# A change to a kernel

A Trainium2 kernel in Tile for eight cores. Each change is traced through the code before it is run; then its result is given, and at the end why.

## The inputs

From the reference program:

~~~python
D_MODEL = 2048
BATCH = 1
SEQ = 256
DEPTH = 2
SB_HEADS = 8
SB_HEAD_DIM = 128
SB_WIDTH = SB_HEADS * SB_HEAD_DIM
QUERY_BLOCK = 128
SSM_WIDTH = D_MODEL // 4
SSM_GROUP = 16
SSM_GROUPS = SSM_WIDTH // SSM_GROUP
SSM_STATE = 64
SCAN_CHUNK = 128
DT_MIN = 1e-3
DT_MAX = 1e-1
MEM_TOKENS = 256
MEM_HEADS = 4
MEM_HEAD_DIM = 128
MEM_WIDTH = MEM_HEADS * MEM_HEAD_DIM
N_BRANCHES = 3
IN_WIDTH = 3 * SB_WIDTH + SSM_WIDTH + MEM_WIDTH + N_BRANCHES * D_MODEL
D_FF = ((8 * D_MODEL + 3 * 256 - 1) // (3 * 256)) * 256
DN_ALPHA = (2 * DEPTH) ** 0.25
DN_BETA = (8 * DEPTH) ** -0.25
LN_EPS = 1e-5
kernel_name = "hybrid_sb_s5_mem_deepnorm"
~~~

The reference program's inputs, by name, type and shape, before any split over the cores:

~~~text
x: bfloat16 [1, 256, 2048]
mem: bfloat16 [1, 256, 2048]
w_in: bfloat16 [2, 2048, 10240]
b_in: bfloat16 [2, 10240]
sb_w_out: bfloat16 [2, 1024, 2048]
ssm_lambda_re: bfloat16 [2, 32, 64]
ssm_lambda_im: bfloat16 [2, 32, 64]
ssm_log_dt: bfloat16 [2, 32]
ssm_b_re: bfloat16 [2, 32, 64, 16]
ssm_b_im: bfloat16 [2, 32, 64, 16]
ssm_c_re: bfloat16 [2, 32, 16, 64]
ssm_c_im: bfloat16 [2, 32, 16, 64]
ssm_d: bfloat16 [2, 512]
ssm_w_glu: bfloat16 [2, 512, 1024]
ssm_w_out: bfloat16 [2, 512, 2048]
mem_w_kv: bfloat16 [2, 2048, 1024]
mem_w_out: bfloat16 [2, 512, 2048]
w_o: bfloat16 [2, 2048, 2048]
ln1_g: bfloat16 [2, 2048]
ln1_b: bfloat16 [2, 2048]
ffn_w_gate_up: bfloat16 [2, 2048, 11264]
ffn_w_down: bfloat16 [2, 5632, 2048]
ln2_g: bfloat16 [2, 2048]
ln2_b: bfloat16 [2, 2048]
~~~

## The kernel

This version passes the check below. Parts that the changes do not touch are left out, as marked.

~~~python
from contextlib import ExitStack
import concourse.bass as bass
import concourse.tile as tile
from concourse import mybir
BF = mybir.dt.bfloat16
F32 = mybir.dt.float32
I32 = mybir.dt.int32
AL = mybir.AluOpType
AF = mybir.ActivationFunctionType
X = mybir.AxisListType.X
ALL = ("core_a", "core_b", "hbm")
GROUPS = [list(range(8))]
D = 2048
ALPHA = 4.0 ** 0.25
EPS = 1e-5
FF = 5632
FFC = 704
TWO_PI = 6.2831845
INV_2PI = 0.15915494309189535
MAGIC = 12582912.0
SCALE = 128.0 ** -0.5
def input_shard_spec():
# ... lines 23 to 38 left out
def kernel(tc, ins, outs):
    nc = tc.nc
    V, S, PE, G, SP = nc.vector, nc.scalar, nc.tensor, nc.gpsimd, nc.sync
# ... lines 42 to 44 left out
    half = pid // 4
    with (
        nc.allow_non_contiguous_dma(reason="small parameter loads"),
        tc.sbuf_pool(name="const", bufs=1) as cp,
        tc.sbuf_pool(name="wts", bufs=1) as wp,
        tc.sbuf_pool(name="act", bufs=1) as ap,
        tc.sbuf_pool(name="tmp", bufs=2) as tp,
        tc.psum_pool(name="acc", bufs=6) as pacc,
        tc.psum_pool(name="ptr", bufs=2) as ptr,
    ):
        ctx = ExitStack()
        EN = mybir.EngineType
        ctx.enter_context(tc.manual_schedule(engines={EN.PE}))
        bulk = []
        DEPTH = 3
        def load1(dst, src):
            i = SP.dma_start(out=dst, in_=src)
            if len(bulk) >= DEPTH:
                tc.add_manual_dep(
                    i.ins, bulk[-DEPTH].ins.name,
                    mybir.DependencyInfo(mybir.DependencyClass.Sync, mybir.DependencyReason.DATA),
                    reason="few loads in flight",
                )
            bulk.append(i)
        def load(dst, src, step=None):
            n = dst.shape[1]
            step = step or n
            for k in range(0, n, step):
                load1(dst[:, k:k + step], src[:, k:k + step])
        def exchange(dst, src, stream, **pattern):
            with tc.collective(replica_groups=GROUPS, shared_outs=[dst], sems=1, stream=stream) as cc:
                inc = cc.remote_dma_broadcast_einops(dst, src, remote_sem=cc.sems[0], **pattern)
                cc.wait_inc(cc.sems[0], inc, acquire=[dst])
        def acc(name="acc"):
            return pacc.tile([128, 512], F32, name=name, tag="acc")
        xnat = ap.tile([128, 4, D], BF, name="xnat", tag="hbuf")
        boot = wp.tile([128, 2, 4096], BF, name="boot", tag="wdn")
# ... lines 82 to 84 left out
        ident = cp.tile([128, 128], BF, name="ident")
# ... lines 86 to 88 left out
        mth = cp.tile([128, 128], F32, name="mth")
# ... lines 90 to 92 left out
        jvi = cp.tile([128, 42], I32, name="jvi")
        G.iota(jvi[:, 0:9], pattern=[[1, 9]], base=0, channel_multiplier=0)
        G.iota(jvi[:, 9:42], pattern=[[1, 33]], base=-1, channel_multiplier=0)
        jv = cp.tile([128, 42], F32, name="jv")
        V.tensor_copy(jv[:], jvi[:])
        same = cp.tile([128, 8, 16], F32, name="same")
# ... lines 99 to 105 left out
        nhalf = cp.tile([128, 1], F32, name="nhalf")
        V.memset(nhalf[:], -0.5)
        ones = cp.tile([128, 1], F32, name="ones")
        V.memset(ones[:], 1.0)
        W = [dict(), dict()]
        def win(l):
            return ins["w_in"][l].rearrange("(k p) e -> p k e", p=128)
        def load_u(l):
            t = W[l]["u"] = wp.tile([128, 16, 64], BF, name="wu", tag="wu")
            load(t[:], win(l)[:, :, bass.ds(pid * 64 + 3072, 64)])
        def load_qkv(l, which):
            if "qkv" not in W[l]:
                W[l]["qkv"] = wp.tile([128, 3, 16, 128], BF, name="wqkv", tag="wqkv")
            for t in which:
                load(W[l]["qkv"][:, t], win(l)[:, :, bass.ds(pid * 128 + 1024 * t, 128)], 8)
        def load_kv(l):
            t = W[l]["kv"] = wp.tile([128, 16, 128], BF, name="wkv", tag="wkv")
            load(t[:], ins["mem_w_kv"][l].rearrange("(p k) e -> p k e", k=16))
        def load_qm(l):
            t = W[l]["qm"] = wp.tile([128, 16, 128], BF, name="wqm", tag="wqm")
            load(t[:], win(l)[:, :, bass.ds(head * 128 + 3584, 128)], 8)
        def load_gate(l, b):
            t = W[l][f"g{b}"] = wp.tile([128, 16, 256], BF, name=f"wg{b}", tag=f"wg{b}")
            load(t[:], win(l)[:, :, bass.ds(pid * 256 + 4096 + 2048 * b, 256)], 4)
        def load_small(l):
            w = W[l]
            blk = ap.tile([128, 40, 256], BF, name="wsmall", tag="hbuf")
            w["glu"] = blk[0:64, 0:8, :]
            glu = ins["ssm_w_glu"][l].rearrange("(r p) e -> p r e", p=64)
            load(blk[0:64, 0:8, 0:128], glu[:, :, bass.ds(head * 128, 128)])
            load(blk[0:64, 0:8, 128:256], glu[:, :, bass.ds(head * 128 + 512, 128)])
            w["sb"] = blk[:, 8:16, :]
            load(w["sb"], ins["sb_w_out"][l].rearrange("(k p) e -> p k e", p=128), 4)
            w["mem"] = blk[:, 20:24, :]
            load(w["mem"], ins["mem_w_out"][l].rearrange("(k p) e -> p k e", p=128))
            w["ssm"] = blk[:, 16:20, :]
            load(w["ssm"], ins["ssm_w_out"][l].rearrange("(k p) e -> p k e", p=128))
            w["o"] = blk[:, 24:40, :].rearrange("p (j n) e -> p j (n e)", j=2)
            for j in range(2):
                for n in range(0, D, 1024):
                    load1(w["o"][:, j, n:n + 1024], ins["w_o"][l][j * 128:j * 128 + 128, n:n + 1024])
        def load_gu(l, blocks):
            src = ins["ffn_w_gate_up"][l].rearrange("(k p) e -> p k e", p=128)
            for b in blocks:
                if b < 2:
                    for i, n in enumerate(("gate", "up")):
                        t = W[l][f"{n}{b}"] = wp.tile([128, 16, 256], BF, name=f"w{n}{b}", tag=("wga", "wg")[b] + str(i))
                        load(t[:], src[:, :, bass.ds(pid * FFC + FF * i + 256 * b, 256)], 4)
                else:
                    t = W[l]["gu2"] = wp.tile([128, 16, 384], BF, name="wgu2", tag="wqkv")
                    for i in range(2):
                        load(t[:, :, 192 * i:192 * i + 192], src[:, :, bass.ds(pid * FFC + FF * i + 512, 192)], 4)
        def load_down(l):
            t = W[l]["down"] = wp.tile([128, 6, D], BF, name="wdown", tag="wdn")
            src = ins["ffn_w_down"][l]
            for i in range(5):
                for n in range(0, D, 1024):
                    load1(t[:, i, n:n + 1024], src[i * 128:i * 128 + 128, n:n + 1024])
            load1(t[0:64, 5, :], src[640:704, :])
        P = [dict(), dict()]
        srow = cp.tile([4, 2 * 128 + 2], BF, name="srow")
        brow = boot[0:4, 1, :].rearrange("p (i c) -> p i c", i=2)
        cn = cp.tile([64, 2, 2, 2, 64], BF, name="cn")
        prow = cp.tile([18, 256], BF, name="prow")
        col = cp.tile([128, 2, 18], F32, name="col")
        lnp = cp.tile([128, 4, 2, 256], BF, name="lnp")
        LN = ("ln1_g", "ln2_g", "ln1_b", "ln2_b")
        def load_ssm_params():
            for i, n in enumerate(("ssm_lambda_re", "ssm_lambda_im")):
                SP.dma_start(out=srow[:, i * 128:i * 128 + 128], in_=ins[n].rearrange("l (q g) p -> (l q) (g p)", q=2))
            SP.dma_start(out=srow[:, 256:258], in_=ins["ssm_log_dt"].rearrange("l (q g) -> (l q) g", q=2))
            for i, n in enumerate(("ssm_b_re", "ssm_b_im")):
                SP.dma_start(out=brow[:, i], in_=ins[n].rearrange("l (q g) p c -> (l q) (g p c)", q=2))
            for i, n in enumerate(("ssm_c_re", "ssm_c_im")):
                SP.dma_start(out=cn[:, i, :, 0, :], in_=ins[n].rearrange("l g c p -> (g c) l p"))
        def load_params():
            b_in = ins["b_in"]
            G.memset(prow[:], 0.0)
            row = lambda r, n: prow[2 * r:2 * r + 2, 0:n]
            G.dma_start(out=row(0, 64), in_=b_in[:, bass.ds(pid * 64 + 3072, 64)])
            G.dma_start(out=row(2, 128), in_=b_in[:, bass.ds(pid * 128 + 1024, 128)])
            G.dma_start(out=row(1, 128), in_=b_in[:, bass.ds(pid * 128, 128)])
            for b in range(3):
                G.dma_start(out=row(4 + b, 256), in_=b_in[:, bass.ds(pid * 256 + 4096 + 2048 * b, 256)])
            G.dma_start(out=row(3, 128), in_=b_in[:, bass.ds(head * 128 + 3584, 128)])
            G.dma_start(out=row(7, 64), in_=ins["ssm_d"][:, :])
            G.dma_start(out=row(8, 128), in_=b_in[:, bass.ds(pid * 128 + 2048, 128)])
        def load_ln():
            for i, n in enumerate(LN):
                for l in range(2):
                    src = ins[n][l].rearrange("(c f) -> c f", c=8).unsqueeze(1).to_broadcast([8, 16, 256])
                    G.dma_start(out=lnp[:, i, l, :], in_=src)
        def prep_params():
            t = ptr.tile([128, 1024], BF, name="prt", tag="tr")
            for j in range(2):
                PE.transpose(t[:, j * 18:j * 18 + 18], prow[:, j * 128:j * 128 + 128], ident[0:18, 0:18])
            V.tensor_copy(col[:].rearrange("p j r -> p (j r)"), t[:, 0:36])
            V.tensor_scalar(col[:, :, 8:14], col[:, :, 8:14], 0.5, None, AL.mult)
            c = lambda r, l, j=0, n=128: col[0:n, j, 2 * r + l:2 * r + l + 1]
            for l in range(2):
                P[l].update(b_u=c(0, l, n=64), b_q=c(1, l), b_k=c(2, l), b_qm=c(3, l), d=c(7, l, n=64), b_v=c(8, l),
                            b_g=[[c(4 + b, l, j) for j in range(2)] for b in range(3)])
        def prep_ln():
            G.tensor_scalar(lnp[:, 0:2], lnp[:, 0:2], 0.5, None, AL.mult)
            for l in range(2):
                for i, n in enumerate(LN):
                    P[l][n] = lnp[:, i, l]
        pw = cp.tile([128, 3, 4, 9], F32, name="pw")
        cs = cp.tile([128, 2, 4, 42], F32, name="cs")
        sinS = cp.tile([128, 2, 4, 33], F32, name="sinS")
        bb = cp.tile([128, 2, 4, 16], F32, name="bb")
        mg = cp.tile([128, 4, 9], F32, name="mg")
        shared = {"pf": "mt2", "wr": "mt1", "turns": "mt0", "tag": "me", "tbg": "gl_th", "tav": "gl_y", "tbv": "gl_y2",
                  "bd": "mt1"}
        f = lambda nm, shape, dt=F32: tp.tile(shape, dt, name=f"sp_{nm}", tag=shared.get(nm, f"sp_{nm}"), bufs=1)
        def prep_scalars():
# ... lines 222 to 224 left out
            t = ptr.tile([128, 1024], BF, name="srt", tag="tr")
            rows = [srow[:, 0:128], srow[:, 128:256], drow[:].rearrange("r g p -> r (g p)"), srow[:, 0:128]]
            rows += [brow[:, i, c::16] for i in range(2) for c in range(16)]
            for n, s in enumerate(rows):
                PE.transpose(t[:, 4 * n:4 * n + 4], s, ident[0:4, 0:4])
            pf = f("pf", [128, 4, 36])
            V.tensor_copy(pf[:].rearrange("p r n -> p n r"), t[:, 0:144].rearrange("p (n r) -> p n r", r=4))
            lre, lim = pf[:, :, 0:1], pf[:, :, 1:2]
            bre, bim = pf[:, :, 4:20], pf[:, :, 20:36]
            dt = f("dt", [128, 4, 1])
            S.activation(dt[:], pf[:, :, 2:3], AF.Exp)
            ar, tr, t8 = f("ar", [128, 4, 1]), f("tr", [128, 4, 1]), f("t8", [128, 4, 1])
            V.tensor_mul(tr[:], lim, dt[:])
            V.tensor_mul(ar[:], lre, dt[:])
            V.tensor_scalar(tr[:], tr[:], INV_2PI, None, AL.mult)
            def wrap(x):
                n = tp.tile([128, 4, 42], F32, name="sp_wr", tag="mt1", bufs=1)
                n = n[:, :, 0:x.shape[2]]
                V.tensor_scalar(n, x, MAGIC, None, AL.add)
                V.tensor_scalar(n, n, MAGIC, None, AL.subtract)
                V.tensor_sub(x, x, n)
# ... lines 246 to 289 left out
        def prep_tables(l):
            p = P[l]
            L = slice(2 * l, 2 * l + 2)
            p["cos"], p["sinS"] = cs[:, 0, L, 9:42], sinS[:, :, L, :]
            decay = cp.tile([128, 2, 2, 17], F32, name="decay", tag="s_decay")
# ... lines 295 to 298 left out
            sw = tp.tile([128, 2, 2, 8, 64], BF, name="sw", tag="part", bufs=1)
# ... lines 300 to 302 left out
            ck = cp.tile([128, 2, 2, 9, 64], BF, name="ck", tag="s_ck")
            G.memset(ck[:], 0.0)
            def cplx(E, nm, dst, n, xr, xi, ar_, ai_, op):
                ta, tb = f("ta" + nm, [128, 2, 9, 16]), f("tb" + nm, [128, 2, 9, 16])
                E.tensor_tensor(ta[:, :, 0:n], xr, ar_, AL.mult)
                E.tensor_tensor(tb[:, :, 0:n], xi, ai_, AL.mult)
                for g in range(2):
                    for q in range(2):
                        c0 = (2 * q + g) * 16
                        E.tensor_tensor(dst[g * 64:g * 64 + 64, q, :, c0:c0 + 16],
                                        ta[g * 64:g * 64 + 64, q, 0:n], tb[g * 64:g * 64 + 64, q, 0:n], op)
# ... lines 314 to 319 left out
            for r in range(2):
                ct = ptr.tile([128, 1024], BF, name="ct", tag="tr")
# ... lines 322 to 337 left out
            wt = cp.tile([128, 16, 128], BF, name="wt", tag="s_wt")
            for hh in range(2):
                tps = ptr.tile([128, 1024], BF, name="wtp", tag="tr")
# ... lines 341 to 354 left out
            kp = cp.tile([128, 4, 64], BF, name="kp", tag="s_kp")
# ... lines 356 to 359 left out
        def XT(xT, k):
            return xT[:, :, (k % 2) * 8 + k // 2, :]
        def transpose_x(h):
            xT = ap.tile([128, 8, 16, 16], BF, name=f"xT{h}", tag=f"xT{h}", bufs=2)
            for j, copy in enumerate((V.tensor_copy, S.copy)):
                t = ptr.tile([128, 1024], BF, name="xt", tag="tr")
                for c in range(8):
                    k = 2 * c + j
                    PE.transpose(t[:, c * 128:(c + 1) * 128], xnat[:, h, k * 128:(k + 1) * 128], ident[:])
                copy(xT[:, :, j * 8:j * 8 + 8, :].rearrange("p r c t -> p c r t"),
                     t[:].rearrange("p (c r t) -> p c r t", c=8, r=8))
            return xT
        def transpose_mem(h):
            for b, copy in enumerate((V.tensor_copy, S.copy)):
                t = ptr.tile([128, 1024], BF, name="xt", tag="tr")
                for i in range(8):
                    PE.transpose(t[:, i * 128:(i + 1) * 128], xnat[:, 2 + h, b * 8 + i::16], ident[:])
                copy(memT[:, b * 8:b * 8 + 8, h * 128:(h + 1) * 128], t[:].rearrange("p (a c) -> p a c", a=8))
        xa = [None, None]
        class MemKV:
            def __init__(s, l):
                s.l = l
            def mm(s):
                ps = acc("kvps")
                for k in range(16):
                    PE.matmul(ps[:, 0:256], W[s.l]["kv"][:, k, :], memT[:, k, :], start=k == 0, stop=k == 15)
                mine = ap.tile([128, 256], BF, name="kvm", tag="kvm")
                S.copy(mine[:], ps[:, 0:256])
                s.every = ap.tile([128, 8, 256], BF, name="kva", tag="sg1")
                exchange(s.every[:], mine[:], "kv", repeat="R p f -> S p R f")
            def sel(s):
                l = s.l
                sel = ap.tile([128, 2, 256], BF, name="kvs", tag="kvs")
                V.tensor_copy(sel[:, 0:1, :], s.every[:, bass.ds(head, 1), :])
                V.tensor_copy(sel[:, 1:2, :], s.every[:, bass.ds(head + 4, 1), :])
                km = cp.tile([128, 256], BF, name=f"km{l}")
                G.tensor_copy(km[:], sel[:, 0, :])
                vm = cp.tile([128, 2, 128], BF, name=f"vm{l}")
                t = ptr.tile([128, 1024], BF, name="vmt", tag="tr")
                for b in range(2):
                    PE.transpose(t[:, b * 128:(b + 1) * 128], sel[:, 1, b * 128:(b + 1) * 128], ident[:])
                S.copy(vm[:].rearrange("p a b -> p (a b)"), t[:, 0:256])
                P[l]["km"], P[l]["vm"] = km, vm
        class Layer:
            def __init__(s, l):
                s.l, s.w, s.p = l, W[l], P[l]
                s.kT = ap.tile([128, 256], BF, name="kT", tag="kT")
                s.vn = ap.tile([128, 2, 128], BF, name="vn", tag="vn")
                s.last = None
        class Mix:
            def __init__(s, L, h, xT):
                s.L, s.l, s.h, s.xT, s.p, s.w = L, L.l, h, xT, L.p, L.w
                s.out = ap.tile([128, 256], BF, name="mixo", tag=f"mixo{h}")
                s.gt = ap.tile([128, 3, 2, 128], BF, name="gt", tag=f"gt{h}")
            def t(s, nm, shape, dt=F32):
                return tp.tile(shape, dt, name=nm, tag=nm, bufs=1)
            def th(s, nm, shape, dt=F32):
                return tp.tile(shape, dt, name=nm, tag=f"{nm}{s.h}", bufs=1)
            def u(s):
                s.u2 = u2 = tp.tile([128, 128], BF, name="u2", tag=f"u2{s.h}", bufs=1)
                ups = acc("ups")
                for k in range(16):
                    PE.matmul(ups[0:64, 0:128], s.w["u"][:, k, :], XT(s.xT, k), start=k == 0, stop=k == 15)
                S.activation(u2[0:64, :], ups[0:64, 0:128], AF.Identity, bias=s.p["b_u"])
                S.activation(u2[64:128, 1:128], ups[0:64, 0:127], AF.Identity, bias=s.p["b_u"])
                V.memset(u2[64:128, 0:128:8], 0.0)
            def sps(s):
                u2, p, h = s.u2, s.p, s.h
                sps = acc("sps")
                for q in range(2):
                    for r in range(2):
                        for kk in range(4):
                            c0 = (r * 2 + q) * 16
                            PE.matmul(sps[:, c0:c0 + 16], p["wt"][:, (q * 2 + r) * 4 + kk, :], u2[:, 7 - 2 * kk::8],
                                      start=kk == 0, stop=kk == 3)
                rot = lambda a, i: a[:, :, 16 * h + i:16 * h + i + 16]
                cosb = lambda i: rot(p["cos"], i).unsqueeze(1).to_broadcast([128, 2, 2, 16])
                sin = lambda r, i: rot(p["sinS"][:, r], i)
                m1, m2 = s.t("ss_m1", [128, 2, 2, 17]), s.t("ss_m2", [128, 2, 2, 16])
                sx = s.t("ss_sx", [128, 2, 2, 16])
                gt = tp.tile([128, 2, 2, 17], F32, name="ss_g", tag="ss_g", bufs=2)
                S.copy(sx[:].rearrange("n r q j -> n (r q j)"), sps[:, 0:64])
                if h == 0:
                    V.memset(m1[:, :, :, 0:1], 0.0)
                else:
                    V.tensor_copy(m1[:, :, :, 0:1], s.L.last[:, :, :, 16:17])
                V.tensor_tensor(m1[:, :, :, 1:17], sx[:], cosb(1), AL.mult)
                for r in range(2):
                    V.tensor_mul(m2[:, r], sx[:, 1 - r], sin(r, 1))
                V.tensor_add(m1[:, :, :, 1:17], m1[:, :, :, 1:17], m2[:])
                fl = lambda t: t[:].rearrange("n r q j -> n (r q j)")
                V.tensor_tensor_scan(fl(gt), fl(p["decay"]), fl(m1), 0.0, AL.mult, AL.add)
                s.L.last = gt
                V.tensor_tensor(sx[:], gt[:, :, :, 0:16], cosb(0), AL.mult)
                for r in range(2):
                    V.tensor_mul(m2[:, r], gt[:, 1 - r, :, 0:16], sin(r, 0))
                s.hp = s.t("ss_hp", [128, 2, 2, 16], BF)
                V.tensor_sub(s.hp[:], sx[:], m2[:])
            def yps(s):
                u2, p, hp = s.u2, s.p, s.hp
                yps = acc("yps")
                yv = yps[0:64, 0:128].rearrange("n (j t) -> n j t", t=8)
                uv = u2[:].rearrange("n (j t) -> n j t", t=8)
                for kk in range(4):
                    k = 2 * kk
                    PE.matmul(yv[:, :, k:8], p["kp"][:, kk, :], uv[:, :, 0:8 - k], start=kk == 0, stop=False)
                for t in range(8):
                    for q in range(2):
                        for r in range(2):
                            PE.matmul(yv[:, :, t], p["ck"][:, q, r, t + 1, :], hp[:, r, q, :], start=False,
                                      stop=t == 7 and q == 1 and r == 1)
                y, y2, th = (s.t(f"gl_{n}", [64, 128]) for n in ("y", "y2", "th"))
                V.scalar_tensor_tensor(y[:], u2[0:64, :], p["d"], yps[0:64, 0:128], AL.mult, AL.add)
                V.tensor_mul(y2[:], y[:], y[:])
                V.tensor_scalar(y2[:], y2[:], 0.044715, 1.0, AL.mult, AL.add)
                V.tensor_mul(y2[:], y2[:], y[:])
                S.activation(th[:], y2[:], AF.Tanh, scale=0.7978845608028654)
                gm = ap.tile([64, 128], BF, name="gm", tag=f"gm{s.h}")
                V.scalar_tensor_tensor(gm[:], th[:], 1.0, y[:], AL.add, AL.mult)
                s.ga = ap.tile([64, 8, 128], BF, name="ga", tag=f"ga{s.h}")
                exchange(s.ga[:], gm[:], f"g{s.h}", repeat="R p f -> S p R f")
            def glu(s):
                w = s.w["glu"]
                gs = s.t("gs", [64, 8, 64], BF)
                V.tensor_copy(gs[:], s.ga[:, :, bass.ds(half * 64, 64)])
                pa, pb = acc("gpa"), acc("gpb")
                for dst, c0 in ((pb, 128), (pa, 0)):
                    for r in range(8):
                        PE.matmul(dst[:, 0:64], w[:, r, c0:c0 + 128], gs[:, r, :], start=r == 0, stop=r == 7)
                th = s.t("gth", [128, 64])
                S.activation(th[:], pb[:, 0:64], AF.Tanh, scale=0.25)
                V.scalar_tensor_tensor(s.out[:, 192:256], th[:], 1.0, pa[:, 0:64], AL.add, AL.mult)
            def send(s):
                s.all = ap.tile([128, 8, 256], BF, name="sg", tag=f"sg{s.h}")
                exchange(s.all[:], s.out[:], f"s{s.h}", repeat="R p f -> S p R f")
            def proj(s, t):
                ps = acc("qk")
                for k in range(16):
                    PE.matmul(ps[:, 0:128], s.w["qkv"][:, t, k, :], XT(s.xT, k), start=k == 0, stop=k == 15)
                return ps[:, 0:128]
            def k(s):
                S.activation(s.L.kT[:, s.h * 128:(s.h + 1) * 128], s.proj(1), AF.Identity, bias=s.p["b_k"])
            def q(s):
                s.qT = s.th("qT", [128, 128], BF)
                S.activation(s.qT[:], s.proj(0), AF.Identity, bias=s.p["b_q"])
            def v(s):
                s.vT = s.th("vT", [128, 128], BF)
                S.activation(s.vT[:], s.proj(2), AF.Identity, bias=s.p["b_v"])
            def vt(s):
                t = ptr.tile([128, 1024], BF, name="vt", tag="tr")
                PE.transpose(t[:, 0:128], s.vT[:], ident[:])
                S.copy(s.L.vn[:, s.h, :], t[:, 0:128])
            def z(s):
                n = 128 * (s.h + 1)
                zp = acc("zp")
                PE.matmul(zp[:, 0:n], s.qT[:], s.L.kT[:, 0:n], start=True, stop=True)
                a, pt = s.th("ath", [128, 256]), s.th("apt", [128, 258])
                S.activation(a[:, 0:n], zp[:, 0:n], AF.Tanh, scale=0.5 * SCALE)
                V.tensor_tensor(a[:, n - 128:n], a[:, n - 128:n], mth[:], AL.min)
                V.tensor_scalar(a[:, 0:n], a[:, 0:n], -0.5, 0.5, AL.mult, AL.add)
                V.memset(pt[:, n:n + 1], 1.0)
                V.tensor_tensor_scan(pt[:, 0:n][:, ::-1], a[:, 0:n][:, ::-1], ones[:].to_broadcast([128, n]), 1.0,
                                     AL.mult, AL.mult)
                s.wb = tp.tile([128, 256], BF, name="awb", tag=f"awb{s.h}", bufs=1)
                V.tensor_sub(s.wb[:, 0:n], pt[:, 1:n + 1], pt[:, 0:n])
            def awt(s):
                n = 128 * (s.h + 1)
                t = ptr.tile([128, 1024], BF, name="awt", tag="tr")
                for b in range(s.h + 1):
                    PE.transpose(t[:, b * 128:(b + 1) * 128], s.wb[:, b * 128:(b + 1) * 128], ident[:])
                s.wT = tp.tile([128, 256], BF, name="awT", tag=f"awT{s.h}", bufs=1)
                S.copy(s.wT[:, 0:n], t[:, 0:n])
            def sbp(s):
                ps = acc("sbp")
                for b in range(s.h + 1):
                    PE.matmul(ps[:, 0:128], s.L.vn[:, b, :], s.wT[:, b * 128:(b + 1) * 128], start=b == 0, stop=b == s.h)
                V.tensor_copy(s.out[:, 0:128], ps[:, 0:128])
            def xs(s):
                s.xsel = s.t("xs", [128, 4, 16, 16], BF)
                V.tensor_copy(s.xsel[:], s.xT[:, bass.ds(half * 4, 4), :, :])
            def qm(s):
                ps = acc("qmp")
                for k in range(16):
                    PE.matmul(ps[:, 0:64], s.w["qm"][:, k, :], XT(s.xsel, k), start=k == 0, stop=k == 15)
                s.qmT = s.th("qm", [128, 64], BF)
                S.activation(s.qmT[:], ps[:, 0:64], AF.Identity, bias=s.p["b_qm"])
            def smp(s):
                sp = acc("smp")
                PE.matmul(sp[0:64, 0:256], s.qmT[:], s.p["km"][:], start=True, stop=True)
                mx = tp.tile([64, 4], F32, name="mx", tag="mx")
                V.reduce_max(mx[:, 0:1], sp[0:64, 0:256], axis=X)
                V.tensor_scalar(mx[:, 1:2], mx[:, 0:1], -SCALE, None, AL.mult)
                e = s.t("me", [64, 256])
                S.activation(e[:], sp[0:64, 0:256], AF.Exp, bias=mx[:, 1:2], scale=SCALE, accum_out=mx[:, 2:3])
                V.reciprocal(mx[:, 3:4], mx[:, 2:3])
                s.pb = s.th("mpb", [64, 256], BF)
                V.tensor_scalar(s.pb[:], e[:], mx[:, 3:4], None, AL.mult)
            def mpt(s):
                t = ptr.tile([128, 1024], BF, name="mpt", tag="tr")
                for b in range(2):
                    PE.transpose(t[:, b * 64:(b + 1) * 64], s.pb[:, b * 128:(b + 1) * 128], ident[0:64, 0:64])
                s.pT = s.th("mpT", [128, 2, 64], BF)
                S.copy(s.pT[:].rearrange("p b t -> p (b t)"), t[:, 0:128])
            def mmp(s):
                ps = acc("mmp")
                for b in range(2):
                    PE.matmul(ps[:, 0:64], s.p["vm"][:, b, :], s.pT[:, b, :], start=b == 0, stop=b == 1)
                V.tensor_copy(s.out[:, 128:192], ps[:, 0:64])
            def g(s, b):
                ps = acc("gps")
                for j in range(2):
                    for k in range(16):
                        PE.matmul(ps[:, j * 128:(j + 1) * 128], s.w[f"g{b}"][:, k, j * 128:(j + 1) * 128], XT(s.xT, k),
                                  start=k == 0, stop=k == 15)
                for j in range(2):
                    S.activation(s.gt[:, b, j, :], ps[:, j * 128:(j + 1) * 128], AF.Tanh, scale=0.5, bias=s.p["b_g"][b][j])
            def br(s):
                w, all_ = s.w, s.all
                ps = [acc(f"br{b}") for b in range(3)]
                for b, wt, kn, rhs in (
                    (0, w["sb"], 8, lambda k: all_[:, k, 0:128]),
                    (2, w["mem"], 4, lambda k: all_[:, k::4, 128:192]),
                    (1, w["ssm"], 4, lambda k: all_[:, k::4, 192:256]),
                ):
                    for j in range(2):
                        for k in range(kn):
                            PE.matmul(ps[b][:, j * 128:(j + 1) * 128], wt[:, k, j * 128:(j + 1) * 128], rhs(k),
                                      start=k == 0, stop=k == kn - 1)
                m = [s.t(f"mt{b}", [128, 256]) for b in range(3)]
                gv = lambda b: s.gt[:, b].rearrange("p j t -> p (j t)")
                for b in (0, 2, 1):
                    V.scalar_tensor_tensor(m[b][:], gv(b), 1.0, ps[b][:, 0:256], AL.add, AL.mult)
                    if b == 2:
                        V.tensor_add(m[0][:], m[0][:], m[2][:])
                s.mm = ap.tile([128, 2, 128], BF, name="mrg", tag=f"mrg{s.h}")
                V.scalar_tensor_tensor(s.mm[:].rearrange("p j t -> p (j t)"), m[1][:], 0.25, m[0][:], AL.mult, AL.add)
            def wo(s):
                return Norm(s.L, 1, s.h).sums(lambda n: [(s.mm[:, j, :], s.w["o"][:, j, n]) for j in range(2)])
        class Norm:
            def __init__(s, L, which, h):
                s.L, s.l, s.n, s.h, s.p = L, L.l, which, h, L.p
            def sums(s, terms):
                part = tp.tile([128, D], BF, name="part", tag="part", bufs=1)
                for n in range(4):
                    c = slice(n * 512, n * 512 + 512)
                    ps = acc("pp")
                    t = terms(c)
                    for i, (a, b) in enumerate(t):
                        PE.matmul(ps[:], a, b, start=i == 0, stop=i == len(t) - 1)
                    (S.copy, V.tensor_copy)[n % 2](part[:, c], ps[:])
                s.recv = ap.tile([128, 8, 256], BF, name="recv", tag="recv")
                exchange(s.recv[:], part[:], f"p{s.h}", rearrange="R (S t) (c f) -> S (c t) R f", sizes={"c": 8})
                return s
            def reduce(s):
                h = s.h
                y = s.y = tp.tile([128, 256], F32, name="ly", tag=f"ly{h}", bufs=1)
                z = s.z = tp.tile([128, 256], F32, name="lz", tag=f"lz{h}", bufs=1)
                st = s.st = tp.tile([128, 2], F32, name="lst", tag=f"lst{h}", bufs=1)
                V.tensor_reduce(z[:], s.recv[:].rearrange("p r f -> p f r"), axis=X, op=AL.add)
                V.scalar_tensor_tensor(y[:], xa[h][:], 2.0 * ALPHA, z[:], AL.mult, AL.add, accum_out=st[:, 0:1])
                S.activation(z[:], y[:], AF.Square, accum_out=st[:, 1:2])
            def stats(s):
                h, st = s.h, s.st
                ps = acc("lps")
                PE.matmul(ps[:, 0:2], same[:].rearrange("p c t -> p (c t)"), st[:], start=True, stop=True)
                m = s.m = tp.tile([128, 8], F32, name="lm", tag=f"lm{h}", bufs=1)
                V.tensor_copy(m[:, 0:2], ps[:, 0:2])
                V.scalar_tensor_tensor(m[:, 2:3], m[:, 0:1], m[:, 0:1], m[:, 1:2], AL.mult, AL.subtract)
                V.tensor_scalar(m[:, 3:4], m[:, 2:3], -0.25, EPS, AL.mult, AL.add)
                G.tensor_tensor(m[:, 4:5], m[:, 3:4], nhalf[:], AL.pow)
            def apply(s):
                m, h, z = s.m, s.h, s.z
                V.tensor_scalar(z[:], s.y[:], m[:, 0:1], m[:, 4:5], AL.subtract, AL.mult)
                V.tensor_mul(z[:], z[:], s.p[f"ln{s.n}_g"])
                xo = ap.tile([128, 256], BF, name="lxo", tag="lxo")
                V.tensor_add(xo[:], z[:], s.p[f"ln{s.n}_b"])
                return xo
            def spread(s):
                xo, h = s.apply(), s.h
                t = ptr.tile([128, 1024], BF, name="lt", tag="tr")
                for j in range(2):
                    PE.transpose(t[:, j * 128:(j + 1) * 128], xo[:, j * 128:(j + 1) * 128], ident[:])
                xs = ap.tile([128, 256], BF, name="lxs", tag="lxs")
                V.tensor_copy(xs[:], t[:, 0:256])
                xT = ap.tile([128, 8, 16, 16], BF, name=f"xT{h}", tag=f"xT{h}", bufs=2)
                exchange(xT[:].rearrange("p r k t -> p r (k t)"), xs[:], f"x{h}", repeat="R p f -> S p R f")
                na = ap.tile([128, 256], F32, name="xa", tag=f"xa{h}", bufs=1)
                G.tensor_tensor(na[:], s.z[:], s.p[f"ln{s.n}_b"], AL.add)
                xa[h] = na
                return xT
            def final(s):
                xo, h = s.apply(), s.h
                xf = ap.tile([128, 8, 256], BF, name=f"xf{h}", tag=f"xT{h}", bufs=2)
                exchange(xf[:], xo[:], f"x{h}", repeat="R p f -> S p R f")
                rows = out[h * 128:(h + 1) * 128, :].rearrange("(r t) (c f) -> c t r f", t=16, c=8)
                for c in range(8):
                    SP.dma_start(out=rows[c], in_=xf[c * 16:c * 16 + 16])
        class Ffn:
            def __init__(s, L, h, xT):
                s.L, s.l, s.w, s.h, s.xT = L, L.l, L.w, h, xT
                s.hm = ap.tile([128, 6, 128], BF, name="hm", tag="hm")
            def mm(s, ps, c, w, col):
                for k in range(16):
                    PE.matmul(ps[:, c:c + 128], w[:, k, col:col + 128], XT(s.xT, k), start=k == 0, stop=k == 15)
            def act(s, dst, pg, pu):
                p, n = pg.shape
                th = tp.tile([128, 256], F32, name="fth", tag="fth")
                S.activation(th[0:p, 0:n], pg, AF.Tanh, scale=0.5)
                V.scalar_tensor_tensor(th[0:p, 0:n], th[0:p, 0:n], 1.0, pg, AL.add, AL.mult)
                V.tensor_mul(dst, th[0:p, 0:n], pu)
            def gate(s, b):
                s.pg = acc("fg")
                for i in range(2):
                    s.mm(s.pg, i * 128, s.w[f"gate{b}"], i * 128)
            def up(s, b):
                pu = acc("fu")
                for i in range(2):
                    s.mm(pu, i * 128, s.w[f"up{b}"], i * 128)
                s.act(s.hm[:, 2 * b:2 * b + 2, :].rearrange("p a b -> p (a b)"), s.pg[:, 0:256], pu[:, 0:256])
            def tail(s):
                w = s.w["gu2"]
                px, pyz = acc("fx"), acc("fyz")
                s.mm(px, 0, w, 0)
                s.mm(pyz, 0, w, 128)
                s.mm(pyz, 128, w, 256)
                u4 = tp.tile([128, 128], F32, name="fu4", tag="fu4", bufs=1)
                u5 = tp.tile([64, 128], F32, name="fu5", tag="fu5", bufs=1)
                S.copy(u4[0:64, :], pyz[64:128, 0:128])
                S.copy(u4[64:128, :], pyz[0:64, 128:256])
                S.copy(u5[:], pyz[64:128, 128:256])
                s.act(s.hm[:, 4, :], px[:, 0:128], u4[:])
                s.act(s.hm[0:64, 5, :], pyz[0:64, 0:128], u5[:])
            def down(s):
                n = [128] * 5 + [64]
                return Norm(s.L, 2, s.h).sums(
                    lambda c: [(s.hm[0:n[i], i, :], s.w["down"][0:n[i], i, c]) for i in range(6)])
        load_ssm_params()
        load_params()
        load_u(0)
        load_gate(0, 0)
        load_qkv(0, (1, 0))
        for h in range(2):
# ... lines 702 to 704 left out
        load_qkv(0, (2,))
        load_qm(0)
        load_gate(0, 1)
        load_gate(0, 2)
        xT = [transpose_x(h) for h in range(2)]
        prep_scalars()
        pt = prep_tables(0)
        next(pt)
        prep_params()
        for h in range(2):
            xa[h] = ap.tile([128, 256], BF, name="xr", tag=f"xa{h}")
            src = ins["x"][0, bass.ds(pid * 16 + 128 * h, 16), :].rearrange("t (c f) -> c t f", c=8)
            for c in range(8):
                G.dma_start(out=xa[h][c * 16:c * 16 + 16], in_=src[c])
        load_ln()
        prep_ln()
        L = Layer(0)
        a, b = [Mix(L, h, xT[h]) for h in range(2)]
        a.u()
        b.u()
        a.g(0)
        b.g(0)
        a.k()
        b.k()
        a.q()
        a.z()
        b.q()
        b.z()
        for _ in pt:
            pass
        transpose_mem(0)
        transpose_mem(1)
        load_small(0)
        a.sps()
        b.sps()
        kv = MemKV(0)
        kv.mm()
        load_kv(1)
        load_gu(0, (0,))
        a.v()
        b.v()
        a.awt()
        a.vt()
        b.vt()
        b.awt()
        a.yps()
        a.xs()
        b.xs()
        a.qm()
        a.sbp()
        b.qm()
        b.sbp()
        b.yps()
        kv.sel()
        a.g(1)
        a.smp()
        b.smp()
        b.g(1)
        load_gu(0, (1, 2))
        a.mpt()
        b.mpt()
        a.g(2)
        a.mmp()
        b.mmp()
        a.glu()
        a.send()
        b.g(2)
        b.glu()
        b.send()
        load_u(1)
        load_qm(1)
        load_gate(1, 2)
        kv = MemKV(1)
        kv.mm()
        load_down(0)
        a.br()
        n0 = a.wo()
        b.br()
        n0.reduce()
        kv.sel()
        n1 = b.wo()
        for l in range(2):
            if l == 0:
                load_small(1)
            if l == 0:
                n0.stats()
            x0 = n0.spread()
            n1.reduce()
            A = Ffn(L, 0, x0)
            A.gate(0)
            n1.stats()
            A.up(0)
            A.gate(1)
            x1 = n1.spread()
            A.up(1)
            A.tail()
            n0 = A.down()
            B = Ffn(L, 1, x1)
            if l == 0:
                pt = prep_tables(1)
                next(pt)
            B.tail()
            if l == 0:
                load_qkv(1, (1, 0, 2))
                next(pt)
            B.gate(1)
            B.up(1)
            if l == 0:
                load_gate(1, 0)
                load_gate(1, 1)
                for _ in pt:
                    pass
            n0.reduce()
            n0.stats()
            B.gate(0)
            if l == 0:
                xT0 = n0.spread()
            else:
                n0.final()
            B.up(0)
            if l == 0:
                load_gu(1, (0,))
            n1 = B.down()
            if l == 1:
                n1.reduce()
                n1.stats()
                n1.final()
                break
            load_down(1)
            L = Layer(1)
            a = Mix(L, 0, xT0)
            a.u()
            a.k()
            a.q()
            a.z()
            a.v()
            a.sps()
            a.xs()
            a.g(2)
            a.vt()
            a.awt()
            a.qm()
            n1.reduce()
            a.sbp()
            a.smp()
            n1.stats()
            a.yps()
            a.g(0)
            a.mpt()
            a.mmp()
            b = Mix(L, 1, n1.spread())
            a.g(1)
            b.u()
            b.k()
            b.q()
            a.glu()
            a.send()
            b.z()
            b.v()
            b.sps()
            b.xs()
            load_gu(1, (2,))
            b.g(2)
            b.vt()
            b.awt()
            b.qm()
            b.sbp()
            b.smp()
            a.br()
            n0 = a.wo()
            b.yps()
            b.g(0)
            b.mpt()
            b.mmp()
            n0.reduce()
            b.g(1)
            load_gu(1, (1,))
            b.glu()
            b.send()
            n0.stats()
            b.br()
            n1 = b.wo()
        ctx.close()
~~~

## The check

Each version is built for the chip and then run in the instruction-level simulator with its race detector on. The run must end, and the outputs must be finite and agree with the reference within bounds. A version can fail by a data race, a semaphore race, a deadlock, NaN or inf, wrong values, a read of memory that it has not written, or a refusal by the build. The simulator fills memory that was never written with NaN and refuses most reads of bytes that still belong to an earlier tile. Tile gives a tile its slot at its first write; tiles of one tag take their slots in the order in which the code first writes them, while other ready work may be reordered; a deadlock over slots is found when the kernel is built.

## Change 1, to the kernel above

~~~diff
--- before.py
+++ after.py
@@ -54,7 +54,7 @@
     ):
         ctx = ExitStack()
         EN = mybir.EngineType
-        ctx.enter_context(tc.manual_schedule(engines={EN.PE}))
+        ctx.enter_context(tc.manual_schedule(engines={EN.PE, EN.DVE, EN.Activation}))
         bulk = []
         DEPTH = 3
         def load1(dst, src):
@@ -215,7 +215,7 @@
         sinS = cp.tile([128, 2, 4, 33], F32, name="sinS")
         bb = cp.tile([128, 2, 4, 16], F32, name="bb")
         mg = cp.tile([128, 4, 9], F32, name="mg")
-        shared = {"pf": "mt2", "wr": "mt1", "turns": "mt0", "tag": "me", "tbg": "gl_th", "tav": "gl_y", "tbv": "gl_y2",
+        shared = {"pf": "mt2", "wr": "mt1", "turns": "mt0", "tag": "me0", "tbg": "me1", "tav": "apt0", "tbv": "apt1",
                   "bd": "mt1"}
         f = lambda nm, shape, dt=F32: tp.tile(shape, dt, name=f"sp_{nm}", tag=shared.get(nm, f"sp_{nm}"), bufs=1)
         def prep_scalars():
@@ -383,9 +383,9 @@
                 ps = acc("kvps")
                 for k in range(16):
                     PE.matmul(ps[:, 0:256], W[s.l]["kv"][:, k, :], memT[:, k, :], start=k == 0, stop=k == 15)
-                mine = ap.tile([128, 256], BF, name="kvm", tag="kvm")
+                mine = ap.tile([128, 256], BF, name="kvm", tag="lxo")
                 S.copy(mine[:], ps[:, 0:256])
-                s.every = ap.tile([128, 8, 256], BF, name="kva", tag="sg1")
+                s.every = ap.tile([128, 8, 256], BF, name="kva", tag="recv")
                 exchange(s.every[:], mine[:], "kv", repeat="R p f -> S p R f")
             def sel(s):
                 l = s.l
@@ -468,12 +468,16 @@
                         for r in range(2):
                             PE.matmul(yv[:, :, t], p["ck"][:, q, r, t + 1, :], hp[:, r, q, :], start=False,
                                       stop=t == 7 and q == 1 and r == 1)
-                y, y2, th = (s.t(f"gl_{n}", [64, 128]) for n in ("y", "y2", "th"))
+                y, th = (s.th(f"gl_{n}", [64, 128]) for n in ("y", "th"))
+                y2 = s.t("gl_y2", [64, 128])
                 V.scalar_tensor_tensor(y[:], u2[0:64, :], p["d"], yps[0:64, 0:128], AL.mult, AL.add)
                 V.tensor_mul(y2[:], y[:], y[:])
                 V.tensor_scalar(y2[:], y2[:], 0.044715, 1.0, AL.mult, AL.add)
                 V.tensor_mul(y2[:], y2[:], y[:])
                 S.activation(th[:], y2[:], AF.Tanh, scale=0.7978845608028654)
+                s.y, s.gth = y, th
+            def gelu(s):
+                y, th = s.y, s.gth
                 gm = ap.tile([64, 128], BF, name="gm", tag=f"gm{s.h}")
                 V.scalar_tensor_tensor(gm[:], th[:], 1.0, y[:], AL.add, AL.mult)
                 s.ga = ap.tile([64, 8, 128], BF, name="ga", tag=f"ga{s.h}")
@@ -509,12 +513,15 @@
                 t = ptr.tile([128, 1024], BF, name="vt", tag="tr")
                 PE.transpose(t[:, 0:128], s.vT[:], ident[:])
                 S.copy(s.L.vn[:, s.h, :], t[:, 0:128])
-            def z(s):
+            def zmm(s):
                 n = 128 * (s.h + 1)
                 zp = acc("zp")
                 PE.matmul(zp[:, 0:n], s.qT[:], s.L.kT[:, 0:n], start=True, stop=True)
-                a, pt = s.th("ath", [128, 256]), s.th("apt", [128, 258])
+                s.a = a = s.th("ath", [128, 256])
                 S.activation(a[:, 0:n], zp[:, 0:n], AF.Tanh, scale=0.5 * SCALE)
+            def zd(s):
+                n = 128 * (s.h + 1)
+                a, pt = s.a, s.th("apt", [128, 258])
                 V.tensor_tensor(a[:, n - 128:n], a[:, n - 128:n], mth[:], AL.min)
                 V.tensor_scalar(a[:, 0:n], a[:, 0:n], -0.5, 0.5, AL.mult, AL.add)
                 V.memset(pt[:, n:n + 1], 1.0)
@@ -546,11 +553,13 @@
             def smp(s):
                 sp = acc("smp")
                 PE.matmul(sp[0:64, 0:256], s.qmT[:], s.p["km"][:], start=True, stop=True)
-                mx = tp.tile([64, 4], F32, name="mx", tag="mx")
+                s.mx = mx = tp.tile([64, 4], F32, name="mx", tag="mx")
                 V.reduce_max(mx[:, 0:1], sp[0:64, 0:256], axis=X)
                 V.tensor_scalar(mx[:, 1:2], mx[:, 0:1], -SCALE, None, AL.mult)
-                e = s.t("me", [64, 256])
+                s.e = e = s.th("me", [64, 256])
                 S.activation(e[:], sp[0:64, 0:256], AF.Exp, bias=mx[:, 1:2], scale=SCALE, accum_out=mx[:, 2:3])
+            def soft(s):
+                mx, e = s.mx, s.e
                 V.reciprocal(mx[:, 3:4], mx[:, 2:3])
                 s.pb = s.th("mpb", [64, 256], BF)
                 V.tensor_scalar(s.pb[:], e[:], mx[:, 3:4], None, AL.mult)
@@ -598,6 +607,8 @@
         class Norm:
             def __init__(s, L, which, h):
                 s.L, s.l, s.n, s.h, s.p = L, L.l, which, h, L.p
+                s.xo = None
+                s.scatter = L.l == 0 or which == 1
             def sums(s, terms):
                 part = tp.tile([128, D], BF, name="part", tag="part", bufs=1)
                 for n in range(4):
@@ -607,16 +618,29 @@
                     for i, (a, b) in enumerate(t):
                         PE.matmul(ps[:], a, b, start=i == 0, stop=i == len(t) - 1)
                     (S.copy, V.tensor_copy)[n % 2](part[:, c], ps[:])
-                s.recv = ap.tile([128, 8, 256], BF, name="recv", tag="recv")
-                exchange(s.recv[:], part[:], f"p{s.h}", rearrange="R (S t) (c f) -> S (c t) R f", sizes={"c": 8})
+                if s.scatter:
+                    s.recv = ap.tile([128, 256], BF, name="rsum", tag="rsum")
+                    dst, src = s.recv[:], part[:]
+                    with tc.collective(replica_groups=GROUPS, shared_outs=[dst], shared_ins=[src], sems=1,
+                                       stream=f"p{s.h}") as cc:
+                        inc = cc.remote_dma_broadcast_einops(
+                            dst, src, remote_sem=cc.sems[0], reduce="R (S t) (c f) -> S (c t) f", op=AL.add, sizes={"c": 8})
+                        cc.wait_inc(cc.sems[0], inc, acquire=[dst], acquire_for_writing=[src])
+                else:
+                    s.recv = ap.tile([128, 8, 256], BF, name="recv", tag="recv")
+                    exchange(s.recv[:], part[:], f"p{s.h}", rearrange="R (S t) (c f) -> S (c t) R f", sizes={"c": 8})
                 return s
             def reduce(s):
                 h = s.h
                 y = s.y = tp.tile([128, 256], F32, name="ly", tag=f"ly{h}", bufs=1)
                 z = s.z = tp.tile([128, 256], F32, name="lz", tag=f"lz{h}", bufs=1)
                 st = s.st = tp.tile([128, 2], F32, name="lst", tag=f"lst{h}", bufs=1)
-                V.tensor_reduce(z[:], s.recv[:].rearrange("p r f -> p f r"), axis=X, op=AL.add)
-                V.scalar_tensor_tensor(y[:], xa[h][:], 2.0 * ALPHA, z[:], AL.mult, AL.add, accum_out=st[:, 0:1])
+                total = s.recv
+                if not s.scatter:
+                    total = acc("tot")
+                    for r in range(8):
+                        PE.matmul(total[:, 0:256], ident[:], s.recv[:, r, :], start=r == 0, stop=r == 7)
+                V.scalar_tensor_tensor(y[:], xa[h][:], 2.0 * ALPHA, total[:, 0:256], AL.mult, AL.add, accum_out=st[:, 0:1])
                 S.activation(z[:], y[:], AF.Square, accum_out=st[:, 1:2])
             def stats(s):
                 h, st = s.h, s.st
@@ -629,10 +653,13 @@
                 G.tensor_tensor(m[:, 4:5], m[:, 3:4], nhalf[:], AL.pow)
             def apply(s):
                 m, h, z = s.m, s.h, s.z
+                if s.xo is not None:
+                    return s.xo
                 V.tensor_scalar(z[:], s.y[:], m[:, 0:1], m[:, 4:5], AL.subtract, AL.mult)
                 V.tensor_mul(z[:], z[:], s.p[f"ln{s.n}_g"])
                 xo = ap.tile([128, 256], BF, name="lxo", tag="lxo")
                 V.tensor_add(xo[:], z[:], s.p[f"ln{s.n}_b"])
+                s.xo = xo
                 return xo
             def spread(s):
                 xo, h = s.apply(), s.h
@@ -710,7 +737,6 @@
         prep_scalars()
         pt = prep_tables(0)
         next(pt)
-        prep_params()
         for h in range(2):
             xa[h] = ap.tile([128, 256], BF, name="xr", tag=f"xa{h}")
             src = ins["x"][0, bass.ds(pid * 16 + 128 * h, 16), :].rearrange("t (c f) -> c t f", c=8)
@@ -720,84 +746,93 @@
         prep_ln()
         L = Layer(0)
         a, b = [Mix(L, h, xT[h]) for h in range(2)]
+        prep_params()
         a.u()
         b.u()
         a.g(0)
         b.g(0)
+        next(pt)
         a.k()
         b.k()
+        next(pt)
         a.q()
-        a.z()
+        a.zmm()
         b.q()
-        b.z()
+        b.zmm()
         for _ in pt:
             pass
+        a.sps()
         transpose_mem(0)
+        b.sps()
+        a.zd()
         transpose_mem(1)
         load_small(0)
-        a.sps()
-        b.sps()
         kv = MemKV(0)
         kv.mm()
         load_kv(1)
         load_gu(0, (0,))
-        a.v()
-        b.v()
-        a.awt()
-        a.vt()
-        b.vt()
-        b.awt()
+        b.zd()
         a.yps()
         a.xs()
+        a.v()
+        a.vt()
         b.xs()
+        b.yps()
+        a.gelu()
+        b.v()
+        b.vt()
+        a.awt()
+        b.gelu()
         a.qm()
+        b.qm()
+        b.awt()
         a.sbp()
-        b.qm()
         b.sbp()
-        b.yps()
+        a.g(1)
         kv.sel()
-        a.g(1)
         a.smp()
         b.smp()
         b.g(1)
         load_gu(0, (1, 2))
+        a.soft()
         a.mpt()
-        b.mpt()
+        b.soft()
         a.g(2)
         a.mmp()
+        b.mpt()
         b.mmp()
         a.glu()
         a.send()
-        b.g(2)
         b.glu()
         b.send()
-        load_u(1)
-        load_qm(1)
-        load_gate(1, 2)
         kv = MemKV(1)
         kv.mm()
         load_down(0)
+        load_u(1)
+        load_qm(1)
         a.br()
         n0 = a.wo()
+        b.g(2)
+        load_gate(1, 2)
+        kv.sel()
         b.br()
         n0.reduce()
-        kv.sel()
+        n0.stats()
+        n0.apply()
         n1 = b.wo()
         for l in range(2):
             if l == 0:
                 load_small(1)
-            if l == 0:
-                n0.stats()
             x0 = n0.spread()
-            n1.reduce()
             A = Ffn(L, 0, x0)
             A.gate(0)
-            n1.stats()
             A.up(0)
             A.gate(1)
+            n1.reduce()
+            A.up(1)
+            n1.stats()
+            A.tail()
             x1 = n1.spread()
-            A.up(1)
-            A.tail()
             n0 = A.down()
             B = Ffn(L, 1, x1)
             if l == 0:
@@ -808,14 +843,13 @@
                 load_qkv(1, (1, 0, 2))
                 next(pt)
             B.gate(1)
+            n0.reduce()
             B.up(1)
+            n0.stats()
             if l == 0:
                 load_gate(1, 0)
                 load_gate(1, 1)
-                for _ in pt:
-                    pass
-            n0.reduce()
-            n0.stats()
+            n0.apply()
             B.gate(0)
             if l == 0:
                 xT0 = n0.spread()
@@ -824,6 +858,8 @@
             B.up(0)
             if l == 0:
                 load_gu(1, (0,))
+                for _ in pt:
+                    pass
             n1 = B.down()
             if l == 1:
                 n1.reduce()
@@ -833,55 +869,63 @@
             load_down(1)
             L = Layer(1)
             a = Mix(L, 0, xT0)
+            a.xs()
             a.u()
             a.k()
             a.q()
-            a.z()
+            a.sps()
+            a.zmm()
             a.v()
-            a.sps()
-            a.xs()
-            a.g(2)
-            a.vt()
-            a.awt()
             a.qm()
             n1.reduce()
+            a.zd()
+            a.g(2)
+            a.yps()
+            n1.stats()
+            a.smp()
+            a.vt()
+            a.g(0)
+            a.gelu()
+            a.soft()
+            n1.apply()
+            a.awt()
+            b = Mix(L, 1, n1.spread())
             a.sbp()
-            a.smp()
-            n1.stats()
-            a.yps()
-            a.g(0)
             a.mpt()
             a.mmp()
-            b = Mix(L, 1, n1.spread())
             a.g(1)
+            a.glu()
+            a.send()
+            b.xs()
             b.u()
             b.k()
             b.q()
-            a.glu()
-            a.send()
-            b.z()
+            b.sps()
+            a.br()
+            b.zmm()
             b.v()
-            b.sps()
-            b.xs()
+            b.zd()
+            b.yps()
+            b.qm()
+            n0 = a.wo()
+            b.gelu()
+            b.smp()
+            b.vt()
             load_gu(1, (2,))
             b.g(2)
-            b.vt()
+            b.soft()
             b.awt()
-            b.qm()
             b.sbp()
-            b.smp()
-            a.br()
-            n0 = a.wo()
-            b.yps()
-            b.g(0)
             b.mpt()
             b.mmp()
+            b.glu()
+            b.send()
+            b.g(0)
             n0.reduce()
+            n0.stats()
             b.g(1)
             load_gu(1, (1,))
-            b.glu()
-            b.send()
-            n0.stats()
+            n0.apply()
             b.br()
             n1 = b.wo()
         ctx.close()
~~~

### Trace

1. The hunks, in order.
   - `manual_schedule` grows from PE to PE, DVE and Activation.
   - `shared` moves four scratch tiles to tags `me0`, `me1`, `apt0`, `apt1`.
   - `MemKV.mm` moves to tags `lxo` and `recv`.
   - `yps` splits into `yps` and `gelu`; `gl_y` and `gl_th` become per half, `gl_y2` stays shared.
   - `z` splits into `zmm` and `zd`.
   - `smp` splits into `smp` and `soft`; `me` becomes per half.
   - `Norm.sums` gains a reducing exchange into tag `rsum`; `reduce` reads it, or sums in PSUM by identity matmuls (`tot`).
   - `apply` caches `xo`.
   - The driver sequence is reordered for both layers, with extra `next(pt)` calls.

2. Scratch tags. `tag`/`tbg` at `[128, 2, 9, 16]` F32 are 1152 bytes per partition, against 1024 for `me` `[64, 256]`; `tav`/`tbv` meet `apt` at 1032 bytes. A tag takes the largest size. In layer 0 `for _ in pt: pass` precedes the first `zd` and `smp`. Table 1 runs after layer 0's `soft` calls and ends before `Mix(L, 0, xT0)`. The lifetimes are disjoint.

3. Tags `lxo` and `recv`. Both `MemKV` objects write `kvm` in `lxo`, read it in the exchange, and only afterwards does `n0.apply()` write `lxo`. `kva` for layer 0 is read by `kv.sel()` before the second `kv.mm()`, and the second is read by `sel` before the layer-1 FFN uses `recv`. Each first write finds its predecessor's readers earlier in the program.

4. `rsum`, one slot. The sequence is `n0 = a.wo()`, `n0.reduce()`, `n1 = b.wo()`, `n1.reduce()` inside `l = 0`, then `A.down()`, `n0.reduce()`, `B.down()`, `n1.reduce()` in layer 1, `a.wo()`, `n0.reduce()`, `b.wo()`. Every reader precedes the next writer. At `l = 1` the FFN has `scatter` false and takes `recv`, also alternating. Whether `acquire_for_writing=[src]` after the local wait proves that peers have read `part` depends on the collective's internals, which the printed lines do not show.

5. Operands of the new `reduce`. `total[:, 0:256]` is either BF in SBUF or F32 in PSUM; `xa[h]` is in SBUF, so there is at most one PSUM tensor input, within the limit the Trainium skill's PSUM page gives for VectorE. The identity sum has `start=r == 0`, `stop=r == 7` over 256 columns, which is 1024 bytes of one 2 KiB bank. `z` is now first written by the `Square` activation, before `apply` overwrites it. Legal, and written before read.

6. `next(pt)` in layer 0 now runs three times before the exhausting loop. The yields of `prep_tables` are in left-out lines, so their number stays open.

7. PSUM slots, six in `acc`. `A.gate(1)` holds `pg` across `n1.reduce()` and then `A.up(1)`: at most `pg`, `pu` and one more. `br` holds three and `wo` rotates. No printed stretch holds six with the readers still later.

8. The fixed order on DVE and ACT makes single-slot tags the real question: can a first write on an in-order engine wait for a reader that itself comes behind that engine's later work? Candidates in layer 0 are `gl_y2`, `mx`, `xs` and `ss_*`.
   - `gl_y2`: `b.yps` writes it after `a.yps`'s tanh on ACT read it. That tanh needs only earlier DVE work, so it is free.
   - `mx` has two slots, for a and b, and `soft` reads both. Two live tiles, two slots.
   - `ss_hp`: `b.sps` writes it after `a.yps` has read `a.hp`? The tag is `ss_hp`, from `s.t`, `bufs=1`. Its order is `a.sps()`, `b.sps()`, `a.zd()`, …, `a.yps()`. The PE matmuls of `a.yps` read `hp[:, r, q, :]`, so `V.tensor_sub(s.hp[:], ...)` in `b.sps` must wait for them.

9. Following `ss_hp`. DVE stops at b's `hp` write inside `b.sps`. PE must reach `a.yps`. On PE ahead of it come `transpose_mem(0)`, `b.sps`'s matmuls, `transpose_mem(1)` and `kv.mm`. `transpose_mem(h)` has two rounds, the first evacuated by `V.tensor_copy` and the second by `S.copy`; the `ptr` pool has two slots. `transpose_mem(0)` precedes `b.sps` on DVE, so its copies go through. `transpose_mem(1)`'s `V.tensor_copy` lies behind `b.sps` on DVE and so is stuck. PE's two rounds can still write their two slots, because the earlier ones were released. Then `kv.mm`'s matmuls read `memT[:, k, :]`, whose second 128 columns for `b = 0` come from that stuck `V.tensor_copy`. PE therefore stops in `kv.mm`, ahead of `a.yps`.
   - The cycle: DVE `b.sps` waits for PE `a.yps`; PE `a.yps` is queued behind `kv.mm`; `kv.mm` waits for DVE's copy in `transpose_mem(1)`; that copy is queued behind `b.sps`. In the version before, DVE was not in the manual set, so the copy could be placed ahead of the `hp` write.

10. The `xs` tag shows a second one. `s.xsel = s.t("xs", ...)` has one slot, and `a.xs()` fills it until `a.qm`'s matmuls read it. `b.xs()` on DVE therefore waits for PE `a.qm`. PE has `b.yps`, `b.v`, `b.vt`, `a.awt` before `a.qm`. `b.vt`'s transpose needs `s.vT`, written on ACT by `b.v`. On ACT `b.yps`'s tanh comes before `b.v`, and it reads `y2`, which DVE writes after `b.xs`. So `b.xs` waits for `a.qm`, behind `b.vt`, behind ACT's `b.v`, behind the tanh, behind DVE's `y2`, behind `b.xs`. This closes independently of step 9.

11. Could some slot release break either chain? `t` passes `bufs=1`, overriding the pool's 2, and neither `ss_hp` nor `xs` is altered by the diff. Slots are granted at the first write, and the three engines keep the written order, so no reordering is left. Both loops lie among printed lines and do not depend on peers or timing.

12. Weighing. The open points (collective reads of `part`, the yield count) are uncertain; the two slot cycles hold on every schedule the new manual set permits. They surface while the kernel is built, before any race or value could be observed. The `ss_hp` cycle is first in program order, with `xs` behind it. The forecast is a deadlock over slots.

Verdict before the run: it deadlocks (chance of passing: 3 in 100).

### Result

The version deadlocked.

~~~text
concourse.bass_interp.DeadlockException: Deadlock detected!
Tile ck_1862 (needed by I-1863, InstMemset from kernel.py::304) is waiting for a slot of tag 's_ck' of pool 'const' (bufs=1); all of that tag's slots are held by ck_403.
Tile ss_hp_795 (needed by I-796, InstTensorTensor from kernel.py::457) is waiting for a slot of tag 'ss_hp' (without tag= or offset=, a tile's tag is its name) of pool 'tmp' (bufs=1); all of that tag's slots are held by ss_hp_742.
Tile wkv_860 (needed by I-861, InstDMACopy from kernel.py::61) is waiting for a slot of tag 'wkv' (without tag= or offset=, a tile's tag is its name) of pool 'wts' (bufs=1); all of that tag's slots are held by wkv_232.
If the tiles on a line above must be live at the same time, raise bufs= for their tag or give some of them another tag.
Core 0, ins I-798, InstTensorTensor from kernel.py::525 deadlocked waiting for instruction I-796, InstTensorTensor from kernel.py::457 to start in instruction I-798
Core 0, ins I-799, InstTensorScalarPtr from kernel.py::526 deadlocked waiting for instruction I-798, InstTensorTensor from kernel.py::525 to complete in instruction I-799
Core 0, ins I-800, InstMemset from kernel.py::527 deadlocked waiting for instruction I-799, InstTensorScalarPtr from kernel.py::526 to start in instruction I-800
Core 0, ins I-801, InstTensorScalarPtr from kernel.py::528 deadlocked waiting for instruction I-799, InstTensorScalarPtr from kernel.py::526 to complete in instruction I-801
Core 0, ins I-801, InstTensorScalarPtr from kernel.py::528 deadlocked waiting for instruction I-800, InstMemset from kernel.py::527 to start in instruction I-801
Core 0, ins I-803, InstTensorTensor from kernel.py::531 deadlocked waiting for instruction I-800, InstMemset from kernel.py::527 to complete in instruction I-803
Core 0, ins I-803, InstTensorTensor from kernel.py::531 deadlocked waiting for instruction I-801, InstTensorScalarPtr from kernel.py::528 to complete in instruction I-803
[cut]
~~~

## Why change 1 failed

Another version passed the same check. Against the failing version:

~~~diff
--- before.py
+++ after.py
@@ -453,7 +453,7 @@
                 V.tensor_tensor(sx[:], gt[:, :, :, 0:16], cosb(0), AL.mult)
                 for r in range(2):
                     V.tensor_mul(m2[:, r], gt[:, 1 - r, :, 0:16], sin(r, 0))
-                s.hp = s.t("ss_hp", [128, 2, 2, 16], BF)
+                s.hp = s.th("ss_hp", [128, 2, 2, 16], BF)
                 V.tensor_sub(s.hp[:], sx[:], m2[:])
             def yps(s):
                 u2, p, hp = s.u2, s.p, s.hp
@@ -776,7 +776,6 @@
         a.xs()
         a.v()
         a.vt()
-        b.xs()
         b.yps()
         a.gelu()
         b.v()
@@ -784,10 +783,11 @@
         a.awt()
         b.gelu()
         a.qm()
-        b.qm()
+        b.xs()
         b.awt()
         a.sbp()
         b.sbp()
+        b.qm()
         a.g(1)
         kv.sel()
         a.smp()
~~~

The message reports that `ss_hp_795` cannot get the one slot of tag `ss_hp`, held by `ss_hp_742`. The tag comes from `s.hp = s.t("ss_hp", [128, 2, 2, 16], BF)`, where `t` sets `bufs=1` and carries no half in the name. Change 1 puts DVE and Activation under `manual_schedule`, so DVE keeps the written order `a.sps()`, `transpose_mem(0)`, `b.sps()`, `a.zd()`, `transpose_mem(1)`.

The write `V.tensor_sub(s.hp[:], ...)` of `b.sps` must wait for the matmuls of `a.yps` that read a's `hp`. On PE those stand behind `kv.mm`, which reads `memT`. The quarter of `memT` that `transpose_mem(1)` copies with `V.tensor_copy` (8 of the 16 `k`, 128 of the 256 columns) is queued on DVE behind the stuck write. The loop closes. The message agrees: I-798, I-799 and their successors, the body of `zd`, queue behind I-796. The lines for `wkv` and `s_ck` are likely consequences, since `kv.mm` never releases `wkv_232` and layer 0's `ck_403` is never finished with.

The rule is from the code and Tile's slot behaviour: a first write into a one-slot tag waits for the earlier tile's last reader.

Hunk 1 changes `t` to `th`, giving each half its own tag, which removes this wait: a cure. Hunks 2 and 3 move `b.xs()` behind `a.qm()`, which removes the separate `xs` loop.

On a chip. The build stops while the instructions are being ordered, so no program exists and nothing reaches a chip.

The trace in hindsight. The forecast was right, by the reported cause. Steps 8 and 9 decided it: the `ss_hp` slot, then PE stopping in `kv.mm`. Step 8's "Candidates in layer 0" gives `gl_y2` and `mx` correctly. Step 10's `xs` loop is not in the message and is not run; by the printed order it holds, and the passing version has no such loop, because `b.xs()` follows `a.qm()`.

Step 7 says "at most `pg`, `pu` and one more", which is right for that stretch. The last sentence of step 9 gives only half of the difference: the version before also wrote `transpose_mem(1)` ahead of `a.sps()` and `b.sps()`, so its copy already stood in front of the `hp` write, and change 1 moved it behind `b.sps()`.

Steps 4 and 6 left doubts on `part` and the yields. For `part`, the reducing broadcast is a read, and its 64-count guards later writes of `part`. For the yields, the message names `ck_1862`, a tile of layer 1's tables, so the three `next(pt)` calls of layer 0 were passed without running out of yields; the exact count stays open.

To carry over. When a change fixes the order of DVE and ACT as written, follow each `bufs=1` tag used by both halves: the second half's first write must not stand ahead of work on that engine which the first half's last reader needs.
